# A change to a kernel

A Trainium2 kernel in Tile. Each change is traced through the code before it is run; then its result is given, and at the end why.

## The inputs

From the reference program:

~~~python
D_MODEL = 1024
BATCH = 1
SEQ = 1024
DEPTH = 2
ATTN_HEADS = 4
HEAD_DIM = 64
ATTN_W = ATTN_HEADS * 2 * HEAD_DIM
ROT_DIM = HEAD_DIM // 4
ROPE_THETA = 500000.0
Q_BLOCK = 128
CONV_W = 512
CONV_K = 31
D_FF = ((int(math.ceil(8 * D_MODEL / 3)) + 255) // 256) * 256
N_BRANCH = 2
Q_OFF = 0
K_OFF = Q_OFF + ATTN_W
V_OFF = K_OFF + ATTN_W
C_OFF = V_OFF + ATTN_W
G_OFF = C_OFF + 2 * CONV_W
N_IN = G_OFF + N_BRANCH * D_MODEL
N_MOD = 6
kernel_name = "gated_parallel_diffattn_conformer_hybrid"
_drawn_inputs = setup_inputs
def setup_inputs(seed: int = 0) -> dict:
    key = jax.random.key(seed)
    ks = jax.random.split(key, 24)
    f32 = jnp.float32
    def nrm(k, shape, s):
        return jax.random.normal(k, shape, f32) * s
    L = DEPTH
    return {
        "x": nrm(ks[0], (BATCH, SEQ, D_MODEL), 1.0),
        "c": nrm(ks[1], (BATCH, D_MODEL), 1.0),
        "positions": jnp.broadcast_to(jnp.arange(SEQ, dtype=jnp.int32)[None, :], (BATCH, SEQ)),
        "ada_w": nrm(ks[2], (L, D_MODEL, N_MOD * D_MODEL), 0.1 * D_MODEL ** -0.5),
        "ada_b": nrm(ks[3], (L, N_MOD * D_MODEL), 0.01),
        "norm1_g": 1.0 + nrm(ks[4], (L, D_MODEL), 0.01),
        "w_in": nrm(ks[5], (L, D_MODEL, N_IN), D_MODEL ** -0.5),
        "lambda_q1": nrm(ks[6], (L, HEAD_DIM), 0.1),
        "lambda_k1": nrm(ks[7], (L, HEAD_DIM), 0.1),
        "lambda_q2": nrm(ks[8], (L, HEAD_DIM), 0.1),
        "lambda_k2": nrm(ks[9], (L, HEAD_DIM), 0.1),
        "subln_g": 1.0 + nrm(ks[10], (L, 2 * HEAD_DIM), 0.01),
        "w_attn_o": nrm(ks[11], (L, ATTN_W, D_MODEL), ATTN_W ** -0.5),
        "dw_conv_w": nrm(ks[12], (L, CONV_K, 1, CONV_W), CONV_K ** -0.5),
        "dw_conv_b": nrm(ks[13], (L, CONV_W), 0.01),
        "conv_ln_g": 1.0 + nrm(ks[14], (L, CONV_W), 0.01),
        "conv_ln_b": nrm(ks[15], (L, CONV_W), 0.01),
        "w_conv_o": nrm(ks[16], (L, CONV_W, D_MODEL), CONV_W ** -0.5),
        "w_out": nrm(ks[17], (L, D_MODEL, D_MODEL), D_MODEL ** -0.5),
        "norm2_g": 1.0 + nrm(ks[18], (L, D_MODEL), 0.01),
        "w_ffn_in": nrm(ks[19], (L, D_MODEL, 2 * D_FF), D_MODEL ** -0.5),
        "w_ffn_out": nrm(ks[20], (L, D_FF, D_MODEL), D_FF ** -0.5),
        "final_g": 1.0 + nrm(ks[21], (D_MODEL,), 0.01),
    }
def setup_inputs(seed=0):
    import zlib
    import numpy as np
    out = dict(_drawn_inputs(seed))
    spreads = {}
    factors = {'norm1_g': 6.129,
     'lambda_q2': 5.18,
     'subln_g': 21.958,
     'dw_conv_b': 5.976,
     'conv_ln_g': 27.513,
     'conv_ln_b': 25.007,
     'norm2_g': 6.241,
     'final_g': 30.188}
    for name, (base, spread) in spreads.items():
        noise = np.random.default_rng([zlib.crc32(name.encode()), seed]).standard_normal(out[name].shape)
        drawn = base * np.exp(spread * noise) if base else spread * noise
        out[name] = __import__('jax').numpy.asarray(drawn.astype(out[name].dtype))
    for name, factor in factors.items():
        out[name] = (out[name] * factor).astype(out[name].dtype)
    return out
~~~

## The kernel

This version passes the check below. Parts that the changes do not touch are left out, as marked.

~~~python
import itertools
import math
from collections import deque
from contextlib import ExitStack
import numpy as np
import concourse.bass as bass
from concourse import mybir
F32 = mybir.dt.float32
F32R = mybir.dt.float32r
I32 = mybir.dt.int32
AF = mybir.ActivationFunctionType
ALU = mybir.AluOpType
AX = mybir.AxisListType
PSUM = bass.MemoryType.PSUM
DRAM = bass.MemoryType.DRAM
P = 128
D = 1024
T = 1024
L = 2
KT = D // P
HF = 512
HEADS = 4
D_FF = 2816
FT = D_FF // P
CONV_K = 31
AP_F = True
POOL_C = [(1, 1), (2, 1), (3, 1)]
GATES = [[0] * 8 + [3], [0] * 8 + [3], [0] * 8 + [4], [0] * 8 + [6]]
NCH = 4
CHUNKS = [3, 3, 3, 3, 3, 3, 2, 2]
VW = 48 + 16 + 1 + NCH * CONV_K + 12
VB_ADA, VB_G1, VB_G2, VB_SUB, VB_CW = 0, 48, 56, 64, 65
VB_CB = VB_CW + NCH * CONV_K
VB_LG = VB_CB + 4
VB_LB = VB_LG + 4
SWAP8 = [i ^ 8 for i in range(32)]
MAGIC = 12582912.0
# ... lines 38 to 51 left out
def trunk(tc, a):
    nc = tc.nc
    V, G, S, PE, DQ = nc.vector, nc.gpsimd, nc.scalar, nc.tensor, nc.sync
    top = ExitStack()
    def pool(name, bufs=1, side="left", **k):
        return tc.tile_pool(name=name, bufs=bufs, side=side, reuse_waits="tile", **k)
    cp = top.enter_context(pool("const"))
    sm = top.enter_context(pool("small"))
    wp = top.enter_context(pool("wstream"))
    hp = top.enter_context(pool("hbuf"))
    cvp = top.enter_context(pool("conv"))
    ntp = top.enter_context(pool("ntemp"))
    dr = top.enter_context(tc.tile_pool(name="scratch", bufs=1, space=DRAM))
    pm = top.enter_context(tc.tile_pool(name="pmain", bufs=2, space=PSUM))
    psc = top.enter_context(tc.tile_pool(name="pscore", bufs=2, space=PSUM))
    p1p = top.enter_context(tc.tile_pool(name="pone", bufs=2, space=PSUM))
    def p1(name, w=HF):
        return p1p.tile([P, w], F32, tag="p1", name=name)
    def nt(name, w=HF, dt=F32):
        return ntp.tile([P, w], dt, tag="nt", name=name, bufs=5)
    def pmt(name):
        return pm.tile([P, HF], F32, tag="pm", name=name)
    def psct(name):
        return psc.tile([P, T], F32, tag="sc", name=name, bufs=2)[:, 0:HF]
    def small(name, w, bufs=4, dt=F32):
        return sm.tile([P, w], dt, tag=name, name=name, bufs=bufs)
    xpool = ExitStack()
    xp = xpool.enter_context(pool("x", side="right"))
    xs = [xp.tile([P, T], F32, tag=f"x{j}", name=f"x{j}") for j in range(KT)]
    for j in range(KT):
        DQ.dma_start(xs[j], a["xT"][j])
    ident = cp.tile([P, P], F32, name="ident")
# ... lines 84 to 86 left out
    vec = cp.tile([P, L * VW + 8], F32, name="vec")
    DQ.dma_start(vec, a["vec"])
    invf = cp.tile([P, 1], F32, name="invf")
    DQ.dma_start(invf, a["invf"])
    pos_i = cp.tile([P, 64], I32, name="pos_i")
    DQ.dma_start(pos_i, a["pos"])
    ones = cp.tile([P, P], F32, name="ones")
    G.memset(ones, 1.0)
    nhalf = cp.tile([P, 8], F32, name="nhalf")
    G.memset(nhalf, -0.5)
    ident_r = cp.tile([P, P], F32R, name="ident_r")
    V.tensor_copy(ident_r, ident)
    negm_r = cp.tile([P, P], F32R, name="negm_r")
    V.tensor_copy(negm_r, negm)
    def vcol(l, base, j=0):
        o = l * VW + base + j
        return vec[:, o:o + 1]
    FG = L * VW
    def wslab(src, nk, pl=None):
        w = nk * P
        raw = wp.tile([P, w], F32, tag="wraw", name="wraw", bufs=2)
        DQ.dma_start(raw, src)
        wh, wl = ((pl or wp).tile([P, w], F32R, tag=n, name=n, bufs=2) for n in ("wh", "wl"))
        S.copy(wh, raw)
        G.tensor_tensor(wl, raw, wh.bitcast(F32), op=ALU.subtract)
        return wh, wl
    def linear_half(ps, w, rhs, nk, hf):
        wh, wl = w
        for k in range(nk):
            wc = slice(k * P, (k + 1) * P)
            PE.matmul(ps, wh[:, wc], rhs(0, k, hf), start=(k == 0), stop=False)
            PE.matmul(ps, wh[:, wc], rhs(1, k, hf), start=False, stop=False)
        for k in range(nk):
            wc = slice(k * P, (k + 1) * P)
            PE.matmul(ps, wl[:, wc], rhs(0, k, hf), start=False, stop=(k == nk - 1))
    bg = deque()
    def tick():
        if bg:
            bg.popleft()()
    def linear(w, rhs, nk, evac, name, hfs=(0, 1), pst=pmt):
        tick()
        for hf in hfs:
            ps = pst(name)
            linear_half(ps, w, rhs, nk, hf)
            evac(hf, slice(hf * HF, hf * HF + HF), ps)
    modb = [cp.tile([P, 48], F32, name=f"mod{l}") for l in range(L)]
    acol = [[cp.tile([P, 8], F32, name=f"acol{l}_{n}") for n in range(2)] for l in range(L)]
    gcol = [[cp.tile([P, 8], F32, name=f"gcol{l}_{n}") for n in range(2)] for l in range(L)]
    def silu_c(pl, bufs):
        cb = pl.tile([P, D], F32, tag="adraw", name="cb", bufs=bufs)
        cs = pl.tile([P, D], F32, name="cs", bufs=1)
        DQ.dma_start(cb, a["cb"])
        S.activation(cs, cb, AF.Sigmoid)
        V.tensor_tensor(cs, cs, cb, op=ALU.mult)
        return cs
    def ada_col(l, t, cs, pl, bufs, on_pool=False):
        raw = pl.tile([P, D], F32, tag="adraw", name="adraw", bufs=bufs)
        DQ.dma_start(raw, a["ada_w"][l, t])
        m = modb[l][:, t:t + 1]
        if on_pool:
            G.tensor_tensor(raw, raw, cs, op=ALU.mult)
            S.activation(raw, raw, AF.Copy, accum_out=m)
        else:
            V.scalar_tensor_tensor(raw, raw, 1.0, cs, op0=ALU.mult, op1=ALU.mult, accum_out=m)
        V.tensor_tensor(m, m, vcol(l, t), op=ALU.add)
        b, j = divmod(t, KT)
        if b % 3 == 1:
            n = b // 3
            V.scalar_tensor_tensor(acol[l][n][:, j:j + 1], m, 1.0, vcol(l, VB_G2 if n else VB_G1, j),
                                   op0=ALU.add, op1=ALU.mult)
        elif b % 3 == 2:
            V.tensor_scalar(gcol[l][b // 3][:, j:j + 1], m, 1.0, None, op0=ALU.add)
    Ct = cp.tile([P, T], F32, name="Ct")
    St = cp.tile([P, T], F32, name="St")
    def rope_tables():
        W = 64
        tmp = nt("ropetmp")
        ang, acc, sn, cs = (tmp[:, i * W:(i + 1) * W] for i in range(4))
        hl, t2 = tmp[:, 4 * W:6 * W], tmp[:, 6 * W:8 * W]
        t = t2[:, 0:W]
        ns = ang
        r2 = small("roper", 2 * W, 1)
        ahr = small("ahr", W, 1, F32R)
        V.tensor_copy(ang, pos_i)
        V.tensor_scalar(ang, ang, invf, None, op0=ALU.mult)
        V.tensor_copy(ahr, ang)
        V.tensor_copy(hl[:, 0:W], ahr.bitcast(F32))
        V.tensor_tensor(hl[:, W:], ang, hl[:, 0:W], op=ALU.subtract)
        def reduce1(x, r):
            G.tensor_scalar(r, x, MAGIC, None, op0=ALU.add)
            G.tensor_scalar(r, r, MAGIC, None, op0=ALU.subtract)
            G.tensor_tensor(x, x, r, op=ALU.subtract)
        r = r2[:, 0:W]
        first = True
        for c in reversed(INV2PI):
            G.tensor_scalar(t2, hl, c, None, op0=ALU.mult)
            reduce1(t2, r2)
            reduce1(t2, r2)
            for piece in (t2[:, W:], t2[:, 0:W]):
                if first:
                    G.tensor_copy(acc, piece)
                    first = False
                else:
                    G.tensor_tensor(acc, acc, piece, op=ALU.add)
                    reduce1(acc, r)
        S.activation(sn, acc, AF.Sin, scale=2.0 * math.pi)
        G.tensor_scalar(t, acc, 0.25, None, op0=ALU.add)
        reduce1(t, r)
        S.activation(cs, t, AF.Sin, scale=2.0 * math.pi)
        G.tensor_scalar(ns, sn, -1.0, None, op0=ALU.mult)
        d3 = dr.tile([3, P, W], F32, name="ropescr")
        for i, x in enumerate((cs, sn, ns)):
            DQ.dma_start(d3[i], x)
        G.memset(Ct, 1.0)
        G.memset(St, 0.0)
        def rows(i):
            return d3[i].rearrange("(f c) w -> f (c w)", f=8)
        for base in (0, 64):
            DQ.dma_start(Ct[base:base + 8, :], rows(0))
            DQ.dma_start(Ct[base + 8:base + 16, :], rows(0))
            DQ.dma_start(St[base:base + 8, :], rows(2))
            DQ.dma_start(St[base + 8:base + 16, :], rows(1))
    nlam = cp.tile([P, L], F32, name="nlam")
    subg = cp.tile([P, L], F32, name="subg")
    def lambdas():
        lv = nt("lv", 512)
        DQ.dma_start(lv, a["lamv"])
        pr = nt("pr", 256)
        lv4 = lv.rearrange("p (l q d) -> p l q d", l=L, q=4)
        d = cp.tile([P, 4], F32, name="lamd")
        for l in range(L):
            li = 0.8 - 0.6 * math.exp(-0.3 * l)
            for n in range(2):
                i = l * 2 + n
                V.tensor_tensor(pr[:, i * 64:i * 64 + 64], lv4[:, l, 2 * n, :],
                                lv4[:, l, 2 * n + 1, :], op=ALU.mult)
                V.reduce_sum(d[:, i:i + 1], pr[:, i * 64:i * 64 + 64], axis=AX.X)
            V.tensor_scalar(subg[:, l:l + 1], vcol(l, VB_SUB), 1.0 - li, None, op0=ALU.mult)
        S.activation(d, d, AF.Exp)
        for l in range(L):
            li = 0.8 - 0.6 * math.exp(-0.3 * l)
            V.tensor_tensor(nlam[:, l:l + 1], d[:, 2 * l + 1:2 * l + 2], d[:, 2 * l:2 * l + 1],
                            op=ALU.subtract)
            V.tensor_scalar(nlam[:, l:l + 1], nlam[:, l:l + 1], li, None, op0=ALU.subtract)
    def sum_sq(Sq, xs, hf, j, E=None):
        hs = slice(hf * HF, hf * HF + HF)
        if j == 0:
            S.activation(Sq, xs[j][:, hs], AF.Square)
        else:
            t = nt("sqt")
            S.activation(t, xs[j][:, hs], AF.Square)
            (E or V).tensor_tensor(Sq, Sq, t, op=ALU.add)
    def rstd_diag(Sq, inv_n, eps, pst, nq, dg):
        for q in range(nq):
            PE.matmul(pst[:, q:q + 1], Sq[:, q * P:(q + 1) * P], ones[:, 0:1], start=True, stop=True)
        ms = small("ms", 4)[:, 0:nq]
        V.tensor_scalar(ms, pst[:, 0:nq], inv_n, eps, op0=ALU.mult, op1=ALU.add)
        G.tensor_tensor(ms, ms, nhalf[:, 0:nq], op=ALU.pow)
        for q in range(nq):
            V.tensor_scalar(dg[:, q * P:(q + 1) * P], ident, ms[:, q:q + 1], None, op0=ALU.mult)
        return dg
    def rstd_spread(dg, pb, nq):
        for q in range(nq):
            PE.matmul(pb[:, q * P:(q + 1) * P], ones, dg[:, q * P:(q + 1) * P], start=True, stop=True)
        return pb
    def rstd_bcast(Sq, inv_n, eps, name):
        return rstd_spread(rstd_diag(Sq, inv_n, eps, p1("pst"), 4, nt("dg")), p1(name), 4)
    def hparts(name):
        return [hp.tile([P, KT, HF], F32R, tag="H", name=f"{name}{p}", bufs=4) for p in "hl"]
    def norm_half(xs, hf, pb, ac, bc, name, on_pool=False):
        hh, hl = hparts(name)
        hs = slice(hf * HF, hf * HF + HF)
        for j in range(KT):
            t = nt("ntt")
            V.scalar_tensor_tensor(t, xs[j][:, hs], ac[:, j:j + 1], pb, op0=ALU.mult, op1=ALU.mult)
            if on_pool:
                S.activation(t, t, AF.Identity, bias=bc[:, j:j + 1])
                S.copy(hh[:, j, :], t)
                G.tensor_tensor(hl[:, j, :], t, hh[:, j, :].bitcast(F32), op=ALU.subtract)
            else:
                S.activation(hh[:, j, :], t, AF.Identity, bias=bc[:, j:j + 1])
                V.scalar_tensor_tensor(hl[:, j, :], t, bc[:, j:j + 1], hh[:, j, :].bitcast(F32),
                                       op0=ALU.add, op1=ALU.subtract)
        return hh, hl
    def project_head(l, hd, A, hrhs):
        qs, ks = {}, {}
        def rotate(hs, ps):
            t1 = A.tile([P, HF], F32, tag="rt", name="t1", bufs=4)
            t2 = A.tile([P, HF], F32, tag="rt", name="t2", bufs=4)
            V.stream_shuffle(t1, ps, SWAP8)
            V.tensor_tensor(t2, ps, Ct[:, hs], op=ALU.mult)
            G.tensor_tensor(t1, t1, St[:, hs], op=ALU.mult)
            G.tensor_tensor(t2, t2, t1, op=ALU.add)
            return t2
        def evac_k(hf, hs, ps):
            t2 = rotate(hs, ps)
            for c in range(2):
                src = t2[c * 64:c * 64 + 64, :]
                st = A.tile([P, HF], F32R, tag="ks", name="kst", bufs=8)
                hi = st[c * 64:c * 64 + 64, :]
                S.copy(hi, src)
                V.tensor_tensor(st[(1 - c) * 64:(1 - c) * 64 + 64, :], src, hi.bitcast(F32),
                                op=ALU.subtract)
                ks[(c, hf)] = st
        def evac_q(hf, hs, ps):
            t2 = rotate(hs, ps)
            for c in range(2):
                src = t2[c * 64:c * 64 + 64, :]
                th = A.tile([P, HF], F32R, tag="qs", name="qsh", bufs=12)
                tl = A.tile([P, HF], F32R, tag="qs", name="qsl", bufs=12)
                for r in range(2):
                    S.copy(th[r * 64:r * 64 + 64, :], src)
                for r in range(2):
                    V.tensor_tensor(tl[r * 64:r * 64 + 64, :], src,
                                    th[c * 64:c * 64 + 64, :].bitcast(F32), op=ALU.subtract)
                qs[(c, 0, hf)] = th
                qs[(c, 1, hf)] = tl
        vs = A.tile([P, KT, 2, P], F32R, tag="vs", name="vs", bufs=1)
        def evac_v(hf, hs, ps):
            vf = A.tile([P, HF], F32, tag="rt", name="vf", bufs=4)
            S.copy(vf, ps)
            pt = p1("pvt")
            for q in range(4):
                PE.transpose(pt[:, q * P:(q + 1) * P], vf[:, q * P:(q + 1) * P], ident)
            pt3 = pt.rearrange("p (t d) -> p t d", d=P)
            hi, lo = (vs[:, hf * 4:hf * 4 + 4, i, :] for i in range(2))
            S.copy(hi, pt3)
            V.tensor_tensor(lo, pt3, hi.bitcast(F32), op=ALU.subtract)
        linear(wslab(a["w_in"][l, 4 + hd], KT), hrhs, KT, evac_k, "pk")
        linear(wslab(a["w_in"][l, hd], KT), hrhs, KT, evac_q, "pq")
        linear(wslab(a["w_in"][l, 8 + hd], KT), hrhs, KT, evac_v, "pv")
        return qs, ks, vs
    def attend_head(l, A, qkv, oT, filler):
        qs, ks, vs = qkv
        for hf in range(2):
            pot = None
            o4 = A.tile([P, HF], F32, tag="o4", name="o4", bufs=1)
            for ii in range(4):
                i = hf * 4 + ii
                filler(i)
                n = (i + 1) * P
                qc = slice(ii * P, ii * P + P)
                es = []
                sx = small("sx", 2)
                for c in range(2):
                    ps = psc.tile([P, T], F32, tag="sc", name="psc", bufs=2)
                    for n0 in range(0, n, HF):
                        n1 = min(n, n0 + HF)
                        last = n1 == n
                        PE.matmul(ps[:, n0:n1], qs[(c, 0, hf)][:, qc], ks[(c, n0 // HF)][:, 0:n1 - n0],
                                  start=True, stop=False)
                        PE.matmul(ps[:, n0:n1], qs[(c, 1, hf)][:, qc], ks[(c, n0 // HF)][:, 0:n1 - n0],
                                  start=False, stop=not last)
                    PE.matmul(ps[:, n - P:n], ident_r, negm_r, start=False, stop=True)
                    mx = small("mx", 1)
                    V.reduce_max(mx, ps[:, 0:n], axis=AX.X)
                    nb = small("nb", 1)
                    V.tensor_scalar(nb, mx, -0.125, None, op0=ALU.mult)
                    e = A.tile([P, T], F32, tag="e", name="e", bufs=3)
                    S.activation(e[:, 0:n], ps[:, 0:n], AF.Exp, bias=nb, scale=0.125,
                                 accum_out=sx[:, c:c + 1])
                    es.append(e)
                r = small("r", 2)
                V.reciprocal(r, sx)
                f = small("f", 1)
                V.tensor_scalar(f, sx[:, 0:1], r[:, 1:2], nlam[:, l:l + 1], op0=ALU.mult, op1=ALU.mult)
                at = es[0]
                V.scalar_tensor_tensor(at[:, 0:n], es[1][:, 0:n], f, at[:, 0:n],
                                       op0=ALU.mult, op1=ALU.add)
                po = p1("po", 2 * P)
                for n0 in range(0, n, HF):
# ... lines 358 to 361 left out
                    ath = A.tile([P, HF], F32R, tag="ath", name="ath", bufs=2)
                    atl = A.tile([P, HF], F32R, tag="atl", name="atl", bufs=2)
# ... lines 364 to 384 left out
    xd = dr.tile([KT, P, T], F32, name="xd")
    ud = dr.tile([NCH, P, T], F32, name="ud")
    cd = dr.tile([NCH, P, T], F32, name="cd")
    zd = dr.tile([NCH, P, T], F32, name="zd")
    gd = dr.tile([2 * KT, P, T], F32, name="gd")
    def glu_pool():
        st = ExitStack()
        return st, st.enter_context(pool("glu"))
    def glu_slab(l, i, pl):
        return wslab(a["w_in"][l, (16, 12)[i % 2] + i // 2], KT, pl if i >= 2 else None)
    ust, up = glu_pool()
    ap0 = ust.enter_context(pool("ada0"))
    cs0 = silu_c(ap0, 7)
    Sqs = [nt("Sq") for hf in range(2)]
    for j in range(KT):
        for hf in range(2):
# ... lines 401 to 403 left out
            else:
                t = ap0.tile([P, HF], F32, tag="ht", name="sqt", bufs=4)
# ... lines 406 to 413 left out
    ws = []
    for j in range(KT):
# ... lines 416 to 419 left out
        for hf in range(2):
            hs = slice(hf * HF, hf * HF + HF)
            hh, hl = hs_parts[hf]
            xj = xs[j][:, hs]
            (G if hf else V).tensor_tensor(xj, xj, pbs[hf], op=ALU.mult)
            t = ap0.tile([P, HF], F32, tag="ht", name="ht", bufs=4)
            S.activation(t, xj, AF.Identity, bias=modb[0][:, j:j + 1], scale=acol[0][0][:, j:j + 1])
            S.copy(hh[:, j, :], t)
            V.tensor_tensor(hl[:, j, :], t, hh[:, j, :].bitcast(F32), op=ALU.subtract)
    rope_tables()
    lambdas()
    for l in range(L):
        xpool.close()
        xsrc = a["xT"] if l == 0 else xd
        def hrhs(part, k, hf, hh=hs_parts):
            return hh[hf][part][:, k, :]
        def glu(c, evs=None):
            sgs = {}
            def evac_gb(hf, hs, ps):
                sgs[hf] = up.tile([P, HF], F32, tag="sg", name="sg", bufs=3)
                S.activation(sgs[hf], ps, AF.Sigmoid)
            def evac_ga(hf, hs, ps):
                V.tensor_tensor(sgs[hf], ps, sgs[hf], op=ALU.mult)
                DQ.dma_start(ud[c][:, hs], sgs[hf])
            if evs:
                return evac_gb, evac_ga
            linear(wslab(a["w_in"][l, 16 + c], KT), hrhs, KT, evac_gb, "pgb")
            linear(wslab(a["w_in"][l, 12 + c], KT), hrhs, KT, evac_ga, "pga", pst=psct)
        if l > 0:
            ust, up = glu_pool()
            ws = [glu_slab(l, i, up) for i in range(4)]
        evs = [glu(c, True) for c in range(2)]
        pas = [psc.tile([P, T], F32, tag="sc", name="pga", bufs=2) for c in range(2)]
        for hf in range(2):
            hs = slice(hf * HF, hf * HF + HF)
            for i in range(4):
                c = i // 2
                ps = pas[c][:, hs] if i % 2 else (p1 if c else pmt)("pgb")
                linear_half(ps, ws[i], hrhs, KT, hf)
                evs[c][i % 2](hf, hs, ps)
        for c in range(2, NCH):
            glu(c)
        if l == 0:
            for t in range(16, 48):
                ada_col(0, t, cs0, ap0, 7)
        ust.close()
        osk = ExitStack()
        op = osk.enter_context(pool("oT", side="right"))
        ast = ExitStack()
        A = ast.enter_context(pool("attn"))
        def conv(c):
            E = V
            for hf in range(2):
                uc = cvp.tile([P, 2 * HF + CONV_K - 1], F32, tag="cv", name="uc", bufs=2)
                u, acc = uc[:, 0:HF + CONV_K - 1], uc[:, HF + CONV_K - 1:]
                if hf == 0:
                    G.memset(u[:, 0:CONV_K - 1], 0.0)
                    DQ.dma_start(u[:, CONV_K - 1:], ud[c][:, 0:HF])
                else:
                    DQ.dma_start(u, ud[c][:, HF - CONV_K + 1:T])
                for k in range(CONV_K):
                    w = vcol(l, VB_CW, c * CONV_K + k)
                    if (c, hf) in POOL_C:
                        if k == 0:
                            S.activation(acc, u[:, 0:HF], AF.Identity, bias=vcol(l, VB_CB, c), scale=w)
                        else:
                            t = A.tile([P, HF], F32, tag="ct", name="ct", bufs=1)
                            S.activation(t, u[:, k:k + HF], AF.Copy, scale=w)
                            G.tensor_tensor(acc, acc, t, op=ALU.add)
                    elif k == 0:
                        E.tensor_scalar(acc, u[:, 0:HF], w, vcol(l, VB_CB, c), op0=ALU.mult, op1=ALU.add)
                    else:
                        E.scalar_tensor_tensor(acc, u[:, k:k + HF], w, acc, op0=ALU.mult, op1=ALU.add)
                DQ.dma_start(cd[c][:, hf * HF:hf * HF + HF], acc)
        def conv_norm_steps():
            W = 2 * P
            st = {}
            def cn(name):
                return cvp.tile([P, W], F32, tag="cn", name=name, bufs=4)
            def s1(t):
                d4 = cvp.tile([P, NCH, W], F32, tag="cv", name="d4", bufs=2)
                DQ.dma_start(d4, cd[:, :, t * W:(t + 1) * W].rearrange("c p t -> p c t"))
                csum = cn("csum")
                V.tensor_tensor(csum, d4[:, 0, :], d4[:, 1, :], op=ALU.add)
                V.tensor_tensor(csum, csum, d4[:, 2, :], op=ALU.add)
                V.tensor_tensor(csum, csum, d4[:, 3, :], op=ALU.add)
                st[t] = [d4, csum]
            def s2(t):
                d4, csum = st[t]
                pmu = pmt("pmu")[:, 0:W]
                PE.matmul(pmu, ones, csum, start=True, stop=True)
                vsum = csum
                for c in range(NCH):
                    d = d4[:, c, :]
                    V.scalar_tensor_tensor(d, pmu, -1.0 / 512.0, d, op0=ALU.mult, op1=ALU.add)
                    if c == 0:
                        S.activation(vsum, d, AF.Square)
                    else:
                        sqd = cn("sqd")
                        S.activation(sqd, d, AF.Square)
                        G.tensor_tensor(vsum, vsum, sqd, op=ALU.add)
            def s3(t):
                st[t].append(rstd_diag(st[t][1], 1.0 / 512.0, 1e-5, pmt("pst"), 2, cn("dgc")))
            def s4(t):
                d4, _, dg = st.pop(t)
                pb = rstd_spread(dg, pmt("prl")[:, 0:W], 2)
                for c in range(NCH):
                    d = d4[:, c, :]
                    V.scalar_tensor_tensor(d, d, vcol(l, VB_LG, c), pb, op0=ALU.mult, op1=ALU.mult)
                    G.tensor_scalar(d, d, vcol(l, VB_LB, c), None, op0=ALU.add)
                DQ.dma_start(zd[:, :, t * W:(t + 1) * W].rearrange("c p t -> p c t"), d4)
            for t0 in (0, 2):
                for f in (s1, s2, s3, s4):
                    bg.append(lambda f=f, t0=t0: (f(t0), f(t0 + 1)))
        oT = [op.tile([P, T], F32, tag=f"oT{hd}", name=f"oT{hd}", bufs=1) for hd in range(HEADS)]
        gate_i = iter(range(2 * KT))
        def gates(n):
            for g in itertools.islice(gate_i, n):
                def evac_g(hf, hs, ps):
                    sg = nt("graw")
                    S.copy(sg, ps)
                    DQ.dma_start(gd[g][:, hs], sg)
                linear(wslab(a["w_in"][l, 20 + g], KT), hrhs, KT, evac_g, "pg")
        qkv = project_head(l, 0, A, hrhs)
        for hd in range(HEADS):
            if hd == 2:
                for c in range(NCH):
                    conv(c)
            if hd == 3:
                conv_norm_steps()
            attend_head(l, A, qkv, oT[hd], lambda i: gates(GATES[hd][i]))
            gates(GATES[hd][HEADS * 2])
            if hd + 1 < HEADS:
                qkv = project_head(l, hd + 1, A, hrhs)
        ast.close()
        bst = ExitStack()
        O = bst.enter_context(pool("opart"))
        oparts = [O.tile([P, HEADS, T], F32R, tag="O", name=f"o{p}", bufs=2) for p in "hl"]
        for hd in range(HEADS):
            S.copy(oparts[0][:, hd, :], oT[hd])
            V.tensor_tensor(oparts[1][:, hd, :], oT[hd], oparts[0][:, hd, :].bitcast(F32), op=ALU.subtract)
# ... lines 561 to 563 left out
        B = bst.enter_context(pool("branch"))
        def gin(g):
            sg = B.tile([P, T], F32, tag="zg", name="gin", bufs=6)
            DQ.dma_start(sg, gd[g])
            S.activation(sg, sg, AF.Sigmoid)
            return sg
        early = {g: gin(g) for g in range(2)}
        uparts = [B.tile([P, NCH, T], F32R, tag=f"u{p}", name=f"u{p}", bufs=1) for p in "hl"]
        for c in range(NCH):
            z = B.tile([P, T], F32, tag="zg", name="z", bufs=6)
            DQ.dma_start(z, zd[c])
            for hf in range(2):
# ... lines 576 to 580 left out
                V.tensor_tensor(uparts[1][:, c, hs], sg, uparts[0][:, c, hs].bitcast(F32),
                                op=ALU.subtract)
        def orhs(part, k, hf, oo=oparts):
            return oo[part][:, k, hf * HF:hf * HF + HF]
        def urhs(part, k, hf, uu=uparts):
            return uu[part][:, k, hf * HF:hf * HF + HF]
        mparts = [hparts("m0"), hparts("m1")]
        def branch(j, g, w, rhs):
            sg = early.pop(g) if g in early else gin(g)
            def evac(hf, hs, ps):
                V.tensor_tensor(sg[:, hs], ps, sg[:, hs], op=ALU.mult)
            linear(wslab(a[w][l, j], HEADS), rhs, HEADS, evac, "py", (0, 1), psct if j % 2 else pmt)
            return sg
        ta = {}
        for j in range(KT + 1):
            if j < KT:
                ta[j] = branch(j, j, "w_attn_o", orhs)
            if j > 0:
                tc_ = branch(j - 1, KT + j - 1, "w_conv_o", urhs)
                ta_ = ta.pop(j - 1)
                G.tensor_tensor(ta_, ta_, tc_, op=ALU.add)
                for hf in range(2):
                    hs = slice(hf * HF, hf * HF + HF)
                    S.copy(mparts[hf][0][:, j - 1, :], ta_[:, hs])
                    V.tensor_tensor(mparts[hf][1][:, j - 1, :], ta_[:, hs],
                                    mparts[hf][0][:, j - 1, :].bitcast(F32), op=ALU.subtract)
        def mrhs(part, k, hf, mm=mparts):
            return mm[hf][part][:, k, :]
        bst.close()
        xpool = ExitStack()
        xp = xpool.enter_context(pool(f"x{l}", side="right"))
        xs = [xp.tile([P, T], F32, tag=f"x{j}", name=f"x{j}") for j in range(KT)]
        for j in range(KT):
            DQ.dma_start(xs[j], xsrc[j])
        h2 = [None, None]
        for hf in range(2):
            hs = slice(hf * HF, hf * HF + HF)
            Sq = nt("Sq")
            for j in range(KT):
                ps = psct("pwo")
                linear_half(ps, wslab(a["w_out"][l, j], KT), mrhs, KT, hf)
                V.scalar_tensor_tensor(xs[j][:, hs], ps, gcol[l][0][:, j:j + 1], xs[j][:, hs],
                                       op0=ALU.mult, op1=ALU.add)
                sum_sq(Sq, xs, hf, j)
            pb = rstd_bcast(Sq, 1.0 / D, 1e-6, "prn")
            h2[hf] = norm_half(xs, hf, pb, acol[l][1], modb[l][:, 24:32], "g")
        def h2rhs(part, k, hf, hh=h2):
            return hh[hf][part][:, k, :]
        fst = ExitStack()
        F = fst.enter_context(pool("ffn"))
        if l + 1 < L:
            cs1 = silu_c(F, 1)
        g2 = gcol[l][1]
        gp = {}
        def ffn_in(f, hfs=(0, 1)):
            if f not in gp:
                gp[f] = [F.tile([P, T], F32R, tag="g" + p, name="g" + p, bufs=6) for p in "hl"]
            gh, gl = gp[f]
            tick()
            wg = wslab(a["w_ffn_in"][l, f], KT)
            wu = wslab(a["w_ffn_in"][l, FT + f], KT)
            sgs = {}
            def gate(hf):
                ps = pmt("pfg")
                linear_half(ps, wg, h2rhs, KT, hf)
                sgs[hf] = F.tile([P, HF], F32, tag="fs", name="fsg", bufs=3)
                S.activation(sgs[hf], ps, AF.Sigmoid)
                V.tensor_tensor(sgs[hf], ps, sgs[hf], op=ALU.mult)
            def up(hf):
                ps = pmt("pfu")
                linear_half(ps, wu, h2rhs, KT, hf)
                hs = slice(hf * HF, hf * HF + HF)
                V.tensor_tensor(sgs[hf], ps, sgs[hf], op=ALU.mult)
                S.copy(gh[:, hs], sgs[hf])
                G.tensor_tensor(gl[:, hs], sgs[hf], gh[:, hs].bitcast(F32), op=ALU.subtract)
            for fn in (gate, up):
                tick()
                for hf in hfs:
                    fn(hf)
        def ffn_out(f0, nf, j, hfs):
            w = wslab(a["w_ffn_out"][l, j, :, f0 * P:(f0 + nf) * P], nf)
            def grhs(part, k, hf):
                return gp[f0 + k][part][:, hf * HF:hf * HF + HF]
            for hf in hfs:
                hs = slice(hf * HF, hf * HF + HF)
                ps = psct("pfo")
                linear_half(ps, w, grhs, nf, hf)
                V.scalar_tensor_tensor(xs[j][:, hs], ps, g2[:, j:j + 1], xs[j][:, hs],
                                       op0=ALU.mult, op1=ALU.add)
        for hf in range(2):
            for f in range(2):
                ffn_in(f, (hf,))
        f0 = 0
        for ci, nf in enumerate(CHUNKS[:-1]):
            for f in range(max(f0 + (1 if ci else 0), 2), f0 + nf + 1):
                ffn_in(f)
                if l + 1 < L:
                    for t in range(max(3 * f - 12, 0), min(3 * f - 9, 48)):
                        ada_col(l + 1, t, cs1, F, 1, AP_F)
            for j in range(KT if ci < len(CHUNKS) - 2 else KT // 2):
                ffn_out(f0, nf, j, (0, 1))
            f0 += nf
        nf = CHUNKS[-1]
        np_ = CHUNKS[-2]
        for hf in range(2):
            hs = slice(hf * HF, hf * HF + HF)
            ffn_in(f0 + 1, (hf,))
            for j in range(KT // 2, KT):
                ffn_out(f0 - np_, np_, j, (hf,))
            Sq = nt("Sq")
            for j in range(KT):
                ffn_out(f0, nf, j, (hf,))
                sum_sq(Sq, xs, hf, j)
                if l + 1 < L:
                    DQ.dma_start(xd[j][:, hs], xs[j][:, hs])
            pb = rstd_bcast(Sq, 1.0 / D, 1e-6, "prn")
            if l + 1 < L:
                hs_parts[hf] = norm_half(xs, hf, pb, acol[l + 1][0], modb[l + 1][:, 0:8], "h")
            else:
                for j in range(KT):
                    y = nt("y")
                    V.scalar_tensor_tensor(y, xs[j][:, hs], vec[:, FG + j:FG + j + 1], pb,
                                           op0=ALU.mult, op1=ALU.mult)
# ... lines 704 to 709 left out
    def slabs(w):
        l, k, n = w.shape
        return w.reshape(l, k // P, P, n // P, P).transpose(0, 3, 2, 1, 4).reshape(l, n // P, P, k)
    def cols(v):
        return v.reshape(-1, P).T
# ... lines 715 to 738 left out
def kernel(**inputs):
# ... lines 740 to 744 left out
    for name, v in _layout(inputs).items():
        arrays[f"in_{name}_dram"] = v
        aps[name] = nc.dram_tensor(f"in_{name}_dram", v.shape, mybir.dt.from_np(v.dtype),
                                   kind="ExternalInput").ap()
    aps["out"] = nc.dram_tensor("out_0_dram", (KT, P, T), F32, kind="ExternalOutput").ap()
# ... lines 750 to 755 left out
~~~

## The check

Each version is built for the chip and then run in the instruction-level simulator with its race detector on. The run must end, and the outputs must be finite and agree with the reference within bounds. A version can fail by a data race, a semaphore race, a deadlock, NaN or inf, wrong values, a read of memory that it has not written, or a refusal by the build. The simulator fills memory that was never written with NaN and refuses most reads of bytes that still belong to an earlier tile. Tile gives a tile its slot at its first write; tiles of one tag take their slots in the order in which the code first writes them, while other ready work may be reordered; a deadlock over slots is found when the kernel is built.

## Change 1, to the kernel above

~~~diff
--- before.py
+++ after.py
@@ -23,9 +23,9 @@
 D_FF = 2816
 FT = D_FF // P
 CONV_K = 31
-AP_F = True
-POOL_C = [(1, 1), (2, 1), (3, 1)]
-GATES = [[0] * 8 + [3], [0] * 8 + [3], [0] * 8 + [4], [0] * 8 + [6]]
+CONV = ((0, 0, 0), (0, 1, 1), (1, 0, 0), (2, 0, 0), (3, 0, 0), (1, 1, 1), (2, 1, 0), (3, 1, 0))
+SCB = 3
+PLAN = "P0 A0 g3 P1 A1 g3 P2 C A2 g1 n g1 n g1 n P3 n A3 g1 n g1 n g1 n g1 n g3"
 NCH = 4
 CHUNKS = [3, 3, 3, 3, 3, 3, 2, 2]
 VW = 48 + 16 + 1 + NCH * CONV_K + 12
@@ -63,16 +63,16 @@
     ntp = top.enter_context(pool("ntemp"))
     dr = top.enter_context(tc.tile_pool(name="scratch", bufs=1, space=DRAM))
     pm = top.enter_context(tc.tile_pool(name="pmain", bufs=2, space=PSUM))
-    psc = top.enter_context(tc.tile_pool(name="pscore", bufs=2, space=PSUM))
-    p1p = top.enter_context(tc.tile_pool(name="pone", bufs=2, space=PSUM))
+    psc = top.enter_context(tc.tile_pool(name="pscore", bufs=SCB, space=PSUM))
+    p1p = top.enter_context(tc.tile_pool(name="pone", bufs=8 - 2 - SCB, space=PSUM))
     def p1(name, w=HF):
         return p1p.tile([P, w], F32, tag="p1", name=name)
     def nt(name, w=HF, dt=F32):
-        return ntp.tile([P, w], dt, tag="nt", name=name, bufs=5)
+        return ntp.tile([P, w], dt, tag="nt", name=name, bufs=4)
     def pmt(name):
         return pm.tile([P, HF], F32, tag="pm", name=name)
     def psct(name):
-        return psc.tile([P, T], F32, tag="sc", name=name, bufs=2)[:, 0:HF]
+        return psc.tile([P, HF], F32, tag="sc", name=name, bufs=SCB)
     def small(name, w, bufs=4, dt=F32):
         return sm.tile([P, w], dt, tag=name, name=name, bufs=bufs)
     xpool = ExitStack()
@@ -102,16 +102,19 @@
         o = l * VW + base + j
         return vec[:, o:o + 1]
     FG = L * VW
-    def wslab(src, nk, pl=None):
-        w = nk * P
+    def wslab(src, nk, pl=None, nj=1):
+        w = nk * nj * P
         raw = wp.tile([P, w], F32, tag="wraw", name="wraw", bufs=2)
-        DQ.dma_start(raw, src)
+        if nj > 1:
+            DQ.dma_start(raw.rearrange("p (j k) -> p j k", j=nj), src.rearrange("j p k -> p j k"))
+        else:
+            DQ.dma_start(raw, src)
         wh, wl = ((pl or wp).tile([P, w], F32R, tag=n, name=n, bufs=2) for n in ("wh", "wl"))
         S.copy(wh, raw)
         G.tensor_tensor(wl, raw, wh.bitcast(F32), op=ALU.subtract)
         return wh, wl
-    def linear_half(ps, w, rhs, nk, hf):
-        wh, wl = w
+    def linear_half(ps, w, rhs, nk, hf, j=0):
+        wh, wl = (x[:, j * nk * P:(j + 1) * nk * P] for x in w)
         for k in range(nk):
             wc = slice(k * P, (k + 1) * P)
             PE.matmul(ps, wh[:, wc], rhs(0, k, hf), start=(k == 0), stop=False)
@@ -124,7 +127,6 @@
         if bg:
             bg.popleft()()
     def linear(w, rhs, nk, evac, name, hfs=(0, 1), pst=pmt):
-        tick()
         for hf in hfs:
             ps = pst(name)
             linear_half(ps, w, rhs, nk, hf)
@@ -158,15 +160,15 @@
             V.tensor_scalar(gcol[l][b // 3][:, j:j + 1], m, 1.0, None, op0=ALU.add)
     Ct = cp.tile([P, T], F32, name="Ct")
     St = cp.tile([P, T], F32, name="St")
-    def rope_tables():
+    def rope_tables(pl):
         W = 64
         tmp = nt("ropetmp")
         ang, acc, sn, cs = (tmp[:, i * W:(i + 1) * W] for i in range(4))
         hl, t2 = tmp[:, 4 * W:6 * W], tmp[:, 6 * W:8 * W]
         t = t2[:, 0:W]
         ns = ang
-        r2 = small("roper", 2 * W, 1)
-        ahr = small("ahr", W, 1, F32R)
+        r2 = pl.tile([P, 2 * W], F32, name="roper")
+        ahr = pl.tile([P, W], F32R, name="ahr")
         V.tensor_copy(ang, pos_i)
         V.tensor_scalar(ang, ang, invf, None, op0=ALU.mult)
         V.tensor_copy(ahr, ang)
@@ -296,9 +298,9 @@
                 tl = A.tile([P, HF], F32R, tag="qs", name="qsl", bufs=12)
                 for r in range(2):
                     S.copy(th[r * 64:r * 64 + 64, :], src)
-                for r in range(2):
-                    V.tensor_tensor(tl[r * 64:r * 64 + 64, :], src,
-                                    th[c * 64:c * 64 + 64, :].bitcast(F32), op=ALU.subtract)
+                V.tensor_tensor(tl[c * 64:c * 64 + 64, :], src,
+                                th[c * 64:c * 64 + 64, :].bitcast(F32), op=ALU.subtract)
+                G.tensor_copy(tl[(1 - c) * 64:(1 - c) * 64 + 64, :], tl[c * 64:c * 64 + 64, :].bitcast(F32))
                 qs[(c, 0, hf)] = th
                 qs[(c, 1, hf)] = tl
         vs = A.tile([P, KT, 2, P], F32R, tag="vs", name="vs", bufs=1)
@@ -316,36 +318,42 @@
         linear(wslab(a["w_in"][l, hd], KT), hrhs, KT, evac_q, "pq")
         linear(wslab(a["w_in"][l, 8 + hd], KT), hrhs, KT, evac_v, "pv")
         return qs, ks, vs
-    def attend_head(l, A, qkv, oT, filler):
+    def attend_head(l, A, qkv, oT):
         qs, ks, vs = qkv
         for hf in range(2):
             pot = None
             o4 = A.tile([P, HF], F32, tag="o4", name="o4", bufs=1)
             for ii in range(4):
                 i = hf * 4 + ii
-                filler(i)
                 n = (i + 1) * P
                 qc = slice(ii * P, ii * P + P)
                 es = []
-                sx = small("sx", 2)
+                chunks = [(n0, min(n, n0 + HF)) for n0 in range(0, n, HF)]
+                nk = len(chunks)
+                sx = small("sx", 4)[:, 0:2 * nk]
                 for c in range(2):
-                    ps = psc.tile([P, T], F32, tag="sc", name="psc", bufs=2)
-                    for n0 in range(0, n, HF):
-                        n1 = min(n, n0 + HF)
+                    pss = []
+                    mx = small("mx", 2)
+                    for b, (n0, n1) in enumerate(chunks):
                         last = n1 == n
-                        PE.matmul(ps[:, n0:n1], qs[(c, 0, hf)][:, qc], ks[(c, n0 // HF)][:, 0:n1 - n0],
-                                  start=True, stop=False)
-                        PE.matmul(ps[:, n0:n1], qs[(c, 1, hf)][:, qc], ks[(c, n0 // HF)][:, 0:n1 - n0],
-                                  start=False, stop=not last)
-                    PE.matmul(ps[:, n - P:n], ident_r, negm_r, start=False, stop=True)
-                    mx = small("mx", 1)
-                    V.reduce_max(mx, ps[:, 0:n], axis=AX.X)
+                        ps = psct("psc")
+                        pss.append(ps)
+                        ksb = ks[(c, b)][:, 0:n1 - n0]
+                        PE.matmul(ps[:, 0:n1 - n0], qs[(c, 0, hf)][:, qc], ksb, start=True, stop=False)
+                        PE.matmul(ps[:, 0:n1 - n0], qs[(c, 1, hf)][:, qc], ksb, start=False, stop=not last)
+                        if last:
+                            PE.matmul(ps[:, n1 - n0 - P:n1 - n0], ident_r, negm_r, start=False, stop=True)
+                        V.reduce_max(mx[:, b:b + 1], ps[:, 0:n1 - n0], axis=AX.X)
                     nb = small("nb", 1)
-                    V.tensor_scalar(nb, mx, -0.125, None, op0=ALU.mult)
-                    e = A.tile([P, T], F32, tag="e", name="e", bufs=3)
-                    S.activation(e[:, 0:n], ps[:, 0:n], AF.Exp, bias=nb, scale=0.125,
-                                 accum_out=sx[:, c:c + 1])
+                    V.tensor_scalar(nb, mx[:, 0:1], mx[:, nk - 1:nk], -0.125, op0=ALU.max, op1=ALU.mult)
+                    e = A.tile([P, T], F32, tag="e", name="e", bufs=4)
+                    for b, (n0, n1) in enumerate(chunks):
+                        S.activation(e[:, n0:n1], pss[b][:, 0:n1 - n0], AF.Exp, bias=nb, scale=0.125,
+                                     accum_out=sx[:, 2 * b + c:2 * b + c + 1])
                     es.append(e)
+                if nk > 1:
+                    V.tensor_tensor(sx[:, 0:2], sx[:, 0:2], sx[:, 2:4], op=ALU.add)
+                sx = sx[:, 0:2]
                 r = small("r", 2)
                 V.reciprocal(r, sx)
                 f = small("f", 1)
@@ -426,7 +434,7 @@
             S.activation(t, xj, AF.Identity, bias=modb[0][:, j:j + 1], scale=acol[0][0][:, j:j + 1])
             S.copy(hh[:, j, :], t)
             V.tensor_tensor(hl[:, j, :], t, hh[:, j, :].bitcast(F32), op=ALU.subtract)
-    rope_tables()
+    rope_tables(ap0)
     lambdas()
     for l in range(L):
         xpool.close()
@@ -449,12 +457,11 @@
             ust, up = glu_pool()
             ws = [glu_slab(l, i, up) for i in range(4)]
         evs = [glu(c, True) for c in range(2)]
-        pas = [psc.tile([P, T], F32, tag="sc", name="pga", bufs=2) for c in range(2)]
         for hf in range(2):
             hs = slice(hf * HF, hf * HF + HF)
             for i in range(4):
                 c = i // 2
-                ps = pas[c][:, hs] if i % 2 else (p1 if c else pmt)("pgb")
+                ps = (pmt, psct, p1, p1 if hf else psct)[i]("pg")
                 linear_half(ps, ws[i], hrhs, KT, hf)
                 evs[c][i % 2](hf, hs, ps)
         for c in range(2, NCH):
@@ -467,9 +474,9 @@
         op = osk.enter_context(pool("oT", side="right"))
         ast = ExitStack()
         A = ast.enter_context(pool("attn"))
-        def conv(c):
+        def conv(work):
             E = V
-            for hf in range(2):
+            for c, hf, on_pool in work:
                 uc = cvp.tile([P, 2 * HF + CONV_K - 1], F32, tag="cv", name="uc", bufs=2)
                 u, acc = uc[:, 0:HF + CONV_K - 1], uc[:, HF + CONV_K - 1:]
                 if hf == 0:
@@ -479,7 +486,7 @@
                     DQ.dma_start(u, ud[c][:, HF - CONV_K + 1:T])
                 for k in range(CONV_K):
                     w = vcol(l, VB_CW, c * CONV_K + k)
-                    if (c, hf) in POOL_C:
+                    if on_pool:
                         if k == 0:
                             S.activation(acc, u[:, 0:HF], AF.Identity, bias=vcol(l, VB_CB, c), scale=w)
                         else:
@@ -495,7 +502,7 @@
             W = 2 * P
             st = {}
             def cn(name):
-                return cvp.tile([P, W], F32, tag="cn", name=name, bufs=4)
+                return cvp.tile([P, W], F32, tag="cn", name=name, bufs=3)
             def s1(t):
                 d4 = cvp.tile([P, NCH, W], F32, tag="cv", name="d4", bufs=2)
                 DQ.dma_start(d4, cd[:, :, t * W:(t + 1) * W].rearrange("c p t -> p c t"))
@@ -540,17 +547,19 @@
                     S.copy(sg, ps)
                     DQ.dma_start(gd[g][:, hs], sg)
                 linear(wslab(a["w_in"][l, 20 + g], KT), hrhs, KT, evac_g, "pg")
-        qkv = project_head(l, 0, A, hrhs)
-        for hd in range(HEADS):
-            if hd == 2:
-                for c in range(NCH):
-                    conv(c)
-            if hd == 3:
+        qkv = {}
+        for op_, n in ((t[0], int(t[1:] or 0)) for t in PLAN.split()):
+            if op_ == "P":
+                qkv[n] = project_head(l, n, A, hrhs)
+            elif op_ == "A":
+                attend_head(l, A, qkv.pop(n), oT[n])
+            elif op_ == "g":
+                gates(n)
+            elif op_ == "C":
+                conv(CONV)
                 conv_norm_steps()
-            attend_head(l, A, qkv, oT[hd], lambda i: gates(GATES[hd][i]))
-            gates(GATES[hd][HEADS * 2])
-            if hd + 1 < HEADS:
-                qkv = project_head(l, hd + 1, A, hrhs)
+            elif op_ == "n":
+                tick()
         ast.close()
         bst = ExitStack()
         O = bst.enter_context(pool("opart"))
@@ -585,33 +594,38 @@
         def urhs(part, k, hf, uu=uparts):
             return uu[part][:, k, hf * HF:hf * HF + HF]
         mparts = [hparts("m0"), hparts("m1")]
-        def branch(j, g, w, rhs):
-            sg = early.pop(g) if g in early else gin(g)
-            def evac(hf, hs, ps):
-                V.tensor_tensor(sg[:, hs], ps, sg[:, hs], op=ALU.mult)
-            linear(wslab(a[w][l, j], HEADS), rhs, HEADS, evac, "py", (0, 1), psct if j % 2 else pmt)
-            return sg
-        ta = {}
-        for j in range(KT + 1):
-            if j < KT:
-                ta[j] = branch(j, j, "w_attn_o", orhs)
-            if j > 0:
-                tc_ = branch(j - 1, KT + j - 1, "w_conv_o", urhs)
-                ta_ = ta.pop(j - 1)
-                G.tensor_tensor(ta_, ta_, tc_, op=ALU.add)
+        PYB = itertools.cycle((pmt, psct, psct, p1))
+        def branch(j0, g0, w, rhs):
+            ws = wslab(a[w][l, j0:j0 + 2], HEADS, nj=2)
+            out = []
+            for jj in range(2):
+                g = g0 + j0 + jj
+                sg = early.pop(g) if g in early else gin(g)
                 for hf in range(2):
                     hs = slice(hf * HF, hf * HF + HF)
-                    S.copy(mparts[hf][0][:, j - 1, :], ta_[:, hs])
-                    V.tensor_tensor(mparts[hf][1][:, j - 1, :], ta_[:, hs],
-                                    mparts[hf][0][:, j - 1, :].bitcast(F32), op=ALU.subtract)
+                    ps = next(PYB)("py")
+                    linear_half(ps, ws, rhs, HEADS, hf, jj)
+                    V.tensor_tensor(sg[:, hs], ps, sg[:, hs], op=ALU.mult)
+                out.append(sg)
+            return out
+        ta = {}
+        for j0 in range(0, KT + 2, 2):
+            if j0 < KT:
+                ta[j0] = branch(j0, 0, "w_attn_o", orhs)
+            if j0 > 0:
+                for j, ta_, tc_ in zip((j0 - 2, j0 - 1), ta.pop(j0 - 2), branch(j0 - 2, KT, "w_conv_o", urhs)):
+                    G.tensor_tensor(ta_, ta_, tc_, op=ALU.add)
+                    for hf in range(2):
+                        hs = slice(hf * HF, hf * HF + HF)
+                        S.copy(mparts[hf][0][:, j, :], ta_[:, hs])
+                        V.tensor_tensor(mparts[hf][1][:, j, :], ta_[:, hs],
+                                        mparts[hf][0][:, j, :].bitcast(F32), op=ALU.subtract)
         def mrhs(part, k, hf, mm=mparts):
             return mm[hf][part][:, k, :]
         bst.close()
         xpool = ExitStack()
         xp = xpool.enter_context(pool(f"x{l}", side="right"))
         xs = [xp.tile([P, T], F32, tag=f"x{j}", name=f"x{j}") for j in range(KT)]
-        for j in range(KT):
-            DQ.dma_start(xs[j], xsrc[j])
         h2 = [None, None]
         for hf in range(2):
             hs = slice(hf * HF, hf * HF + HF)
@@ -619,6 +633,8 @@
             for j in range(KT):
                 ps = psct("pwo")
                 linear_half(ps, wslab(a["w_out"][l, j], KT), mrhs, KT, hf)
+                if hf == 0:
+                    DQ.dma_start(xs[j], xsrc[j])
                 V.scalar_tensor_tensor(xs[j][:, hs], ps, gcol[l][0][:, j:j + 1], xs[j][:, hs],
                                        op0=ALU.mult, op1=ALU.add)
                 sum_sq(Sq, xs, hf, j)
@@ -629,7 +645,7 @@
         fst = ExitStack()
         F = fst.enter_context(pool("ffn"))
         if l + 1 < L:
-            cs1 = silu_c(F, 1)
+            cs1 = silu_c(F, 2)
         g2 = gcol[l][1]
         gp = {}
         def ffn_in(f, hfs=(0, 1)):
@@ -643,11 +659,11 @@
             def gate(hf):
                 ps = pmt("pfg")
                 linear_half(ps, wg, h2rhs, KT, hf)
-                sgs[hf] = F.tile([P, HF], F32, tag="fs", name="fsg", bufs=3)
+                sgs[hf] = F.tile([P, HF], F32, tag="fs", name="fsg", bufs=2)
                 S.activation(sgs[hf], ps, AF.Sigmoid)
                 V.tensor_tensor(sgs[hf], ps, sgs[hf], op=ALU.mult)
             def up(hf):
-                ps = pmt("pfu")
+                ps = p1("pfu")
                 linear_half(ps, wu, h2rhs, KT, hf)
                 hs = slice(hf * HF, hf * HF + HF)
                 V.tensor_tensor(sgs[hf], ps, sgs[hf], op=ALU.mult)
@@ -657,16 +673,19 @@
                 tick()
                 for hf in hfs:
                     fn(hf)
-        def ffn_out(f0, nf, j, hfs):
-            w = wslab(a["w_ffn_out"][l, j, :, f0 * P:(f0 + nf) * P], nf)
+        def ffn_out(f0, nf, j0, hfs, post=None):
+            w = wslab(a["w_ffn_out"][l, j0:j0 + 2, :, f0 * P:(f0 + nf) * P], nf, nj=2)
             def grhs(part, k, hf):
                 return gp[f0 + k][part][:, hf * HF:hf * HF + HF]
-            for hf in hfs:
-                hs = slice(hf * HF, hf * HF + HF)
-                ps = psct("pfo")
-                linear_half(ps, w, grhs, nf, hf)
-                V.scalar_tensor_tensor(xs[j][:, hs], ps, g2[:, j:j + 1], xs[j][:, hs],
-                                       op0=ALU.mult, op1=ALU.add)
+            for j in (j0, j0 + 1):
+                for hf in hfs:
+                    hs = slice(hf * HF, hf * HF + HF)
+                    ps = psct("pfo")
+                    linear_half(ps, w, grhs, nf, hf, j - j0)
+                    V.scalar_tensor_tensor(xs[j][:, hs], ps, g2[:, j:j + 1], xs[j][:, hs],
+                                           op0=ALU.mult, op1=ALU.add)
+                    if post:
+                        post(hf, j)
         for hf in range(2):
             for f in range(2):
                 ffn_in(f, (hf,))
@@ -676,8 +695,8 @@
                 ffn_in(f)
                 if l + 1 < L:
                     for t in range(max(3 * f - 12, 0), min(3 * f - 9, 48)):
-                        ada_col(l + 1, t, cs1, F, 1, AP_F)
-            for j in range(KT if ci < len(CHUNKS) - 2 else KT // 2):
+                        ada_col(l + 1, t, cs1, F, 2, True)
+            for j in range(0, KT if ci < len(CHUNKS) - 2 else KT // 2, 2):
                 ffn_out(f0, nf, j, (0, 1))
             f0 += nf
         nf = CHUNKS[-1]
@@ -685,14 +704,15 @@
         for hf in range(2):
             hs = slice(hf * HF, hf * HF + HF)
             ffn_in(f0 + 1, (hf,))
-            for j in range(KT // 2, KT):
+            for j in range(KT // 2, KT, 2):
                 ffn_out(f0 - np_, np_, j, (hf,))
             Sq = nt("Sq")
-            for j in range(KT):
-                ffn_out(f0, nf, j, (hf,))
+            def post(hf, j, Sq=Sq, hs=hs):
                 sum_sq(Sq, xs, hf, j)
                 if l + 1 < L:
                     DQ.dma_start(xd[j][:, hs], xs[j][:, hs])
+            for j in range(0, KT, 2):
+                ffn_out(f0, nf, j, (hf,), post)
             pb = rstd_bcast(Sq, 1.0 / D, 1e-6, "prn")
             if l + 1 < L:
                 hs_parts[hf] = norm_half(xs, hf, pb, acol[l + 1][0], modb[l + 1][:, 0:8], "h")
~~~

### Trace

1. Hunks in diff order.
 - Constants: `AP_F`, `POOL_C`, `GATES` go; `CONV`, `SCB = 3`, `PLAN` arrive.
 - PSUM pools: `psc` 3 slots, `p1p` 3, `sc` tiles become [P, 512]; `nt` bufs 5 to 4.
 - `wslab`/`linear_half`: `nj`, `j`; `tick()` leaves `linear`.
 - `rope_tables(pl)`: `roper`, `ahr` move from `small` to `ap0`.
 - `evac_q`: one V subtract plus a G copy across halves.
 - `attend_head`: per-bank scores, `mx` 2 wide, `sx` 4 wide, `e` bufs 4, filler gone.
 - First GLU: `pas` replaced by one-bank tiles.
 - `conv(work)`, `cn` bufs 3, the PLAN loop.
 - `branch` by pairs, `PYB`; `xs` loads moved; `adraw` bufs 2, `fs` bufs 2, `pfu` in `p1`; `ffn_out` by pairs with `post`.

2. PSUM. Before: pm 2 + sc 2×2 + p1 2 = 8 banks. Now 2 + 3×1 + (8-2-3 = 3) = 8. A [P, 512] F32 tile is 2048 B, one bank. It fits exactly.

3. Could a removed global name still be read? `AP_F` was read in `ada_col(..., AP_F)`, now `True`; `POOL_C` in `conv`, now `on_pool`; `GATES` in the head loop, gone. The old `filler` has no printed reader left.

4. PLAN by hand. Tokens: P0 A0 g3 P1 A1 g3 P2 C A2, three of (g1 n), P3 n A3, four of (g1 n), g3. Gates: 3+3+3+4+3 = 16 = `2 * KT`. `n`: 3+1+4 = 8; `bg` gets 2 t0 × 4 functions = 8. So `zd` is fully written before `DQ.dma_start(z, zd[c])`. `int(t[1:] or 0)` handles "C" and "n". `op_` does not overwrite pool `op`. `oT` is built before the loop.

5. CONV holds (0,0) (0,1) (1,0) (2,0) (3,0) (1,1) (2,1) (3,1): all eight (c, hf). Hence `cd` is complete before `s1` reads it, all of `conv(CONV)` being emitted before `conv_norm_steps()`. The `cv` tag (2 slots): eight `uc` in turn, then two `d4` held from s1 to s4, then the next two. No `uc` is written between them.

6. Does `cn` with 3 slots deadlock? s1(0), s1(1): `csum` ×2 live. s2(0): each `sqd` takes the third slot, released by the G add; three trips, then three more for t=1. s3(0): `dgc` takes the third; the matmuls on `Sq` end csum(0), so `dgc` of t=1 takes its slot. s4 frees all. The peak is 3. If slots rotated strictly, the third `sqd` would already have met live csum(0) with 4 slots, so slots come from a free pool. Closed by `st.pop(t)` ending the last holders.

7. `nt` with 4 slots. Start: two `Sq`, plus `dg` tiles from partly left-out lines, at most two more. Rope and lambdas: `ropetmp`, `lv`, `pr` = 3. FFN: `Sq`, then `sqt` or `dg`, then `ntt`; `Sq` is freed by the pst matmuls. No holder waits on a fifth.

8. Scores. i=0: n=128, chunks [(0,128)], nk=1; the group is start, middle, mask with stop at columns 0:128. i=4: n=640, chunks (0,512), (512,640): the first has `stop=not last` = True; the second has 128 columns, mask at 0:128. i=7: second chunk 512 wide, mask at 384:512, which is columns n-P:n. Each group owns its bank, so no `start` clears another group's bits, a hazard the Trainium skill describes under "PSUM — Partial Sum Buffer".

9. Do 3 `sc` slots suffice for four score tiles? c=0 holds two; its maxima give `nb`, then two exps release them. c=1 takes the third, and its second tile waits only for exp of c=0, which needs nothing from c=1. PE stalls, no cycle.

10. `mx`: for nk=1, `mx[:, nk - 1:nk]` is column 0, and max(a, a)·(-0.125) is right; column 1 is not read. For nk=2 both columns are written. `op0=max` with a [P,1] scalar and `op1=mult` with an immediate is a legal V form. The common `nb` makes exp sums addable. `sx` column 2b+c: (0,0)→0, (1,0)→2, (0,1)→1, (1,1)→3; the add of 2:4 into 0:2 pairs component with component. With nk=1 it is skipped and only 0:2 is read. Lines 358 to 361 and 364 to 384 are left out; the names visible around them (`n`, `at`, `po`, `n0`) keep their meaning.

11. `evac_q` copy. V writes `tl[c*64 : c*64+64]` with `src` and `th` at the same start quadrant. G then reads that half and writes the other, SBUF to SBUF, output F32R from values already rounded. Could the Q7 cores race, since core 4 can read partitions of core 0? The writer is V, and Tile puts a semaphore there; no preceding Pool instruction writes the bytes read. G's ability to shift starts: "GPSIMD Engine Reference" in the Trainium skill speaks of a Pool instruction reading partitions a different core wrote, so such operands likely exist. Both halves of `tl` are written before PE reads 128 rows. Values equal the old ones.

12. `wslab` with nj=2. `w_attn_o`: src [2,128,512], raw [128,1024] viewed (j,512); same 4096 B slot. `ffn_out`: nf=3 gives 768 columns, nf=2 gives 512. `linear_half` slices j*nk*P: j=1, nk=4 → 512:1024; nk=3 → 384:768. With j=0 the old callers get the full slab.

13. First GLU. hf=0: pm, sc, p1, sc; hf=1: pm, sc, p1, p1. Each is evacuated at once; `evs[c][i % 2]` still pairs gb before ga.

14. `branch` and `zg` (6 slots). j0=0: tiles 0,1 (early). j0=2: 2,3, then conv 8,9: six live. The G adds, copies and subtracts free 0,1,8,9. j0=4: 4,5 and 10,11: six again. j0=8: 6,7,14,15. Never seven, and each new `gin` waits only on earlier work. The z tiles (four) plus early (two) also make six. `mparts` slots in `H` wait for the last gate matmuls, which precede on PE.

15. `xs` moved loads. For hf=0 the DMA of `xs[j]` (whole row, both halves) precedes the V update and `sum_sq`; hf=1 reads loaded bytes. `xsrc` is `xT` or `xd`, the latter written by `post` in layer 0 for every j and hf.

16. FFN. `fs` 2 slots: gate(0), gate(1) hold both, up(0), up(1) free them. `ffn_out`: j0 in 0,2,4,6, or 0,2 for the half chunk, then 4,6 per hf; each j gets every chunk once. `post` runs after the last chunk of (hf, j), binds `Sq` and `hs`, and j=0 comes first, as `sum_sq` needs to initialise `Sq`. `pfu` in `p1` has no long-lived neighbour once h2's `pb` is read, except the `pb` of the tail loop.

17. SBUF in the attention phase, bytes per partition.
 - const about 12960; small 2432; wstream 24576; H 65536; cv 8448; cn 3072; nt 8192. Sum 125216.
 - oT 16384; attn: rt 8192, ks 16384, qs 24576, vs 8192, o4 2048, e 16384, ct 2048, ath/atl 8192 = 86016. Total 227616.
 - Before: e -4096, nt +2048, cn +1024, roper/ahr +768 gives 227360.
 The old total already exceeds 208 KiB (212992), so the builder's limit here is higher, at most 224 KiB (229376). Growth is 256 B, leaving 1760 B to that ceiling; the exact limit and any tile in the left-out lines are not visible. FFN: 223520, down from 225312. Ada phase: about 222240, below its old sum.

18. `roper`, `ahr` in `ap0`: used only by `rope_tables(ap0)` at the start; `ust.close()` comes later and `reuse_waits="tile"` orders the next owners of those bytes behind the G chain.

19. Weighing. No step leads to a failure. The remaining risks are the 256 B growth in the attention phase (H) and a slot cycle unseen in left-out lines (D). The riskiest new access is G's cross-half read of `tl`; Tile makes it wait for its producer, `V.tensor_tensor(tl[c * 64:...])`. The forecast is that the version passes.

Verdict before the run: it passes the check (chance of passing: 84 in 100).

### Result

The version passed the check.

## Why change 1 passed

A near version deadlocked:

~~~text
DeadlockException: Deadlock detected!
Tile d4_5270 (needed by I-5271, InstDMACopy from kernel.py::509) is waiting for a slot of tag 'cv' of pool 'conv' (bufs=2); all of that tag's slots are held by d4_4245, d4_4251.
Tile sqd_4324 (needed by I-4325, InstActivation from kernel.py::527) is waiting for a slot of tag 'cn' of pool 'conv' (bufs=2); all of that tag's slots are held by csum_4247, csum_4253.
Tile wh_4606 (needed by I-4608, InstTensorCopy from kernel.py::114) is waiting for a slot of tag 'wh' (without tag= or offset=, a tile's tag is its name) of pool 'wstream' (bufs=2); all of that tag's slots are held by wh_4434, wh_4514.
[cut]
~~~

From that version to this one (the hunks that bear on the fault; 9 others are left out):

~~~diff
--- before.py
+++ after.py
@@ -504,5 +503,5 @@
             st = {}
             def cn(name):
-                return cvp.tile([P, W], F32, tag="cn", name=name, bufs=2)
+                return cvp.tile([P, W], F32, tag="cn", name=name, bufs=3)
             def s1(t):
                 d4 = cvp.tile([P, NCH, W], F32, tag="cv", name="d4", bufs=2)
~~~

The tightest place is the tag `cn` in `conv_norm_steps`. Each queued step runs a pair, `(f(t0), f(t0 + 1))`, so `s1` leaves two `csum` tiles live. `s2` then sets `vsum = csum` and needs a further tile, `sqd = cn("sqd")`, for c = 1, 2, 3. The first `csum` has its last reader in `s3`, where the `pst` matmuls read it after all three `sqd` have been added. The second is still to be read by `s2(t0 + 1)`. The demand is three, and `bufs=3` meets it: each `sqd` is freed by its Pool add. In `s3`, `dgc` takes the third slot, then the one that the first `csum` leaves.

The near version had `bufs=2`. Its message says `sqd_4324` waits for tag 'cn' while `csum_4247` and `csum_4253` hold both slots. Neither can be released, since the squares they wait for need that `sqd`. The line on `d4_5270` follows: `d4_4245` and `d4_4251` are released only by `s4`. The `wh` wait is likely downstream too. The rule, that a tile's slot returns only after all its accessors, comes from Tile's release model, and the message agrees.

This version's PLAN holds eight `n` for eight queued steps. The near version's PLAN and its other differing hunks are not printed, but the slot count above and the message do not need them. The build stopped, so the near version gave no program.

On a chip. No chip run of this version is shown, and a pass in the simulator leaves that open.

The trace in hindsight. The forecast was right. Step 6 decided it: two live `csum` plus one `sqd`, a peak of 3 against 3 slots, which is the count the near version missed by one. One false step. Step 6 closes on "`st.pop(t)` ending the last holders"; the pop only edits a Python dict, and the slots return after the last accessors, the `pst` matmuls for `csum` and the `rstd_spread` matmuls for `dgc`. The additions of step 17 recount as given. The pass settles its open doubt on the builder's space limit, and the slot cycle feared in step 19. Steps 7, 10 and 17 leaned in part on left-out lines.

To carry over. When a change cuts the `bufs` of a tag, count the tiles that are live together in steps run in pairs, and add the temporary that must be written before any of them can be released.
